# A change to a kernel

A Trainium2 kernel in Tile. Each change is traced through the code before it is run; then its result is given, and at the end why.

## The inputs

From the reference program:

~~~python
D_MODEL = 1024
BATCH = 1
SEQ = 256
DEPTH = 2
DEC_BATCH = 1
DEC_SEQ = 512
PAST_LEN = 128
EPS = 1e-6
ROPE_THETA = 500000.0
HY_WIDTH = 1024
HY_SHORT = 3
HY_EMB = 33
HY_BANDS = (HY_EMB - 1) // 2
HY_FILT_HIDDEN = 64
HY_TARGET = 1e-2
HY_FAST_PCT = 0.3
HY_SLOW_PCT = 1.5
GDN_HEADS = 8
GDN_HEAD_DIM = 128
GDN_WIDTH = GDN_HEADS * GDN_HEAD_DIM
GDN_SHORT = 5
GDN_CHUNK = 64
DIL_PATTERNS = ((128, 1), (512, 4), (2048, 16))
N_DIL = len(DIL_PATTERNS)
DIL_HEADS = 4
DIL_HEAD_DIM = 128
DIL_WIDTH = DIL_HEADS * DIL_HEAD_DIM
DIL_BLOCK = 64
SWA_Q_HEADS = 16
SWA_KV_HEADS = 2
SWA_HEAD_DIM = 64
SWA_WIDTH = SWA_Q_HEADS * SWA_HEAD_DIM
SWA_HALF_WINDOW = 128
SWA_BLOCK = 128
MEM_TOKENS = 256
X_HEADS = 4
X_HEAD_DIM = 128
X_WIDTH = X_HEADS * X_HEAD_DIM
EVEN_IN_WIDTHS = (3 * HY_WIDTH, HY_WIDTH, 3 * GDN_WIDTH, GDN_WIDTH, 2 * GDN_HEADS, 2 * GDN_HEADS, X_WIDTH, X_WIDTH)
EVEN_IN = sum(EVEN_IN_WIDTHS)
EVEN_OUT = HY_WIDTH + GDN_WIDTH + X_WIDTH
~~~

The reference program's inputs, by name, type and shape:

~~~text
x_prompt: float32 [1, 256, 1024]
x_sample: float32 [1, 512, 1024]
mem_prompt: float32 [1, 256, 1024]
mem_sample: float32 [1, 256, 1024]
e_pre_g: float32 [1, 1024]
e_post_g: float32 [1, 1024]
e_w_in: float32 [1, 1024, 9248]
e_w_out: float32 [1, 2560, 1024]
hy_conv_w: float32 [1, 3, 3072]
hy_conv_b: float32 [1, 3072]
hy_filt_w1: float32 [1, 33, 64]
hy_filt_b1: float32 [1, 64]
hy_filt_w2: float32 [1, 64, 64]
hy_filt_b2: float32 [1, 64]
hy_filt_w3: float32 [1, 64, 2048]
hy_freq: float32 [1, 64]
hy_skip: float32 [1, 1024]
gdn_conv_w: float32 [1, 5, 3072]
gdn_A_log: float32 [1, 2, 8]
gdn_dt_bias: float32 [1, 2, 8]
gdn_norm_g: float32 [1, 128]
e_mem_g: float32 [1, 1024]
e_w_mem_kv: float32 [1, 1024, 1024]
o_pre_g: float32 [1, 1024]
o_post_g: float32 [1, 1024]
o_w_in: float32 [1, 1024, 8448]
o_w_out: float32 [1, 2048, 1024]
swa_sink: float32 [1, 16]
o_mem_g: float32 [1, 1024]
o_w_mem_kv: float32 [1, 1024, 1024]
~~~

## The kernel

This version passes the check below. Parts that the changes do not touch are left out, as marked.

~~~python
import math
from contextlib import ExitStack
import numpy as np
import concourse.bass as bass
import concourse.tile as tile
from concourse import mybir
F32 = mybir.dt.float32
F32R = mybir.dt.float32r
I32 = mybir.dt.int32
AF = mybir.ActivationFunctionType
ALU = mybir.AluOpType
AX = mybir.AxisListType
PSUM = bass.MemoryType.PSUM
EPS = 1e-6
T = 768
# ... lines 16 to 21 stand in the diff
V_SKIP = V_HCB + 24
V_GCW = V_SKIP + 8
# ... lines 24 to 45 left out
    on = np.pi * (2 * k + 1) / L
# ... lines 47 to 64 left out
    alt = (0.5 / L) * (1.0 - (-1.0) ** n)
# ... lines 66 to 70 left out
    for _, L in GRP:
# ... lines 72 to 96 left out
    p5, p2 = _perm(512), _perm(256)
# ... lines 98 to 110 left out
    def rope(half, first, rows):
        inv = np.float32(500000.0) ** (-np.arange(half, dtype=np.float32) / np.float32(half))
        ang = inv[:, None].astype(np.float32) * pos[None, :]
        c, s = np.cos(ang), np.sin(ang)
        tab = np.zeros((128, 2, T), np.float32)
        tab[:, 0] = 1.0
        for r in first:
            tab[r:r + half, 0], tab[r + half:r + 2 * half, 0] = c, c
            tab[r:r + half, 1], tab[r + half:r + 2 * half, 1] = -s, s
        return tab[:rows]
# ... lines 121 to 124 left out
    cm = np.stack([a <= b, a > b, a >= b, a < b, a == b, np.ones((128, 128), bool)], 1).astype(np.float32)
    f5, g5, a5 = _dft(512)
    f2, g2, a2 = _dft(256)
    emb, dec = _filter_consts()
    nm = np.tile(-np.triu(np.ones((32, 32), np.float32), 1), (4, 1))
    return dict(cm=np.ascontiguousarray(cm), nmask=np.ascontiguousarray(nm), f5=f5, g5=g5, f2=f2, g2=g2,
                alt=np.concatenate([a5, a2], 1), emb=emb, dec=dec, **_odd_consts())
def _pack(inputs):
# ... lines 133 to 147 left out
    order = []
# ... lines 149 to 163 left out
    r2 = lambda s: np.arange(s, s + 256)
# ... lines 165 to 173 left out
    o["wok"] = _chunks(z["o_w_mem_kv"][0], [r(128 * m) for m in range(8)], 128)
    for i, n in ((1, "fw1"), (2, "fw2"), (3, "fw3")):
        o[n] = np.ascontiguousarray(z[f"hy_filt_w{i}"][0])
# ... lines 177 to 183 stand in the diff
        self.tc, self.nc, self.a, self.outs, self.dbg = tc, tc.nc, a, outs, dbg
    def mark(self, label):
        if "marks" in self.dbg:
            n = self.nc.cur_bb.bb.instructions[-1].name
            self.dbg["marks"].append((label, int(n.split("-")[1]) + 1))
    def split(self, hi, lo, src, lo_eng=None):
# ... lines 190 to 198 stand in the diff
            self.split(whl[:, 0], whl[:, 1], raw)
        return whl
    def mm3(self, ps, whl, m0, rhs_hi, rhs_lo, k, first, last, spans):
        mm = self.nc.tensor.matmul
        wh, wl = (whl[:, i, k, m0:m0 + ps.shape[0]] for i in range(2))
        for s, e in spans:
            mm(ps[:, s:e], wh, rhs_hi[:, s:e], start=first, stop=False)
        for s, e in spans:
            mm(ps[:, s:e], wh, rhs_lo[:, s:e], start=False, stop=False)
        for s, e in spans:
            mm(ps[:, s:e], wl, rhs_hi[:, s:e], start=False, stop=last)
    def proj(self, whl, m0=0):
        ps = self.pp.tile([128, 1024], F32, tag="pp", name="pp")[:, :T]
# ... lines 212 to 214 left out
    def bank(self):
        return self.pb.tile([128, 512], F32, tag="pb", name="pb")
    def rstd_from(self, pool, st, n):
        nc = self.nc
        r = pool.tile([128, n], F32, tag="rstd", name="rstd", bufs=1)
# ... lines 220 to 247 stand in the diff
            t = pool.tile([128, n], F32, tag=f"{tag}{k}", name="ld", bufs=1)
            self.nc.sync.dma_start(out=t, in_=src)
            out.append(t)
        return out
    def vec(self, i):
        return self.vecs[:, i:i + 1]
# ... lines 254 to 259 left out
        for _ in range(3):
# ... lines 261 to 264 left out
    def silu2(self, pool, out, src):
        nc = self.nc
        t = pool.tile([128, T], F32, tag=self.thtag, name="th", bufs=self.thbufs)
        nc.scalar.activation(out=t, in_=src, func=AF.Tanh, scale=0.5)
        nc.vector.scalar_tensor_tensor(out=out, in0=t, scalar=1.0, in1=src, op0=ALU.add, op1=ALU.mult)
# ... lines 270 to 307 stand in the diff
        mm = nc.tensor.matmul
        pw = self.pp.tile([128, 1024], F32, tag="pp", name="pp")[:32, :T]
# ... lines 310 to 313 left out
        ps = self.bank()
# ... lines 315 to 318 left out
        beta = p.tile([128, TT, 16], F32, tag="beta", name="beta")
# ... lines 320 to 335 left out
        ex = p.tile([128, 6, TT, 8], F32, tag="gex", name="gex")
# ... lines 337 to 340 left out
        self.g, self.beta, self.gex, self.gneg = g, beta, ex, neg
    def conv(self, out, ps, taps, tile_ix, width, bias=None):
# ... lines 343 to 365 left out
    def gdn_decay(self, p, h):
        nc = self.nc
        self.mark("g.E%d" % h)
        E = []
        for d in range(2):
            e = p.tile([128, TT, 128], F32, tag="E", name="E", bufs=2)
            nc.gpsimd.tensor_tensor(out=e, in0=self.cm[:, None, 2 * d, :].to_broadcast([128, TT, 128]),
                                    in1=self.g[:, :, 8 * d + h, None].to_broadcast([128, TT, 128]), op=ALU.mult)
            for t0, n in ((0, 4), (4, 2)):
                pt = self.bank()
                o = pt[:, :128 * n].rearrange("p (t d) -> p t d", t=n)
# ... lines 377 to 384 stand in the diff
        for i, nm in enumerate(("q", "k", "v")):
            w = self.wload(we[n0 + i], self.wp, 128)
# ... lines 387 to 394 left out
            self.silu2(p, dst, acc)
        w = self.wload(we[n0 + 3], self.wp, 128)
        ps = self.proj(w)
# ... lines 398 to 404 stand in the diff
        kt = p.tile([128, TT, 128], F32, tag="kt", name="kt", bufs=2)
        nv = p.tile([128, TT, 128], F32, tag="nv", name="nv", bufs=2)
        ss = p.tile([128, 2, TT], F32, tag="ss", name="ss", bufs=2)
        rs = p.tile([128, 2, TT], F32, tag="rs", name="rs", bufs=2)
        for which in range(2):
            sqs = p.tile([128, TT, 128], F32, tag="vs", name="sqs")
            for t0, n in ((0, 4), (4, 2)):
                pt = self.bank()
# ... lines 413 to 445 stand in the diff
            pt = self.bank()
            for t in range(t0, t0 + 2):
                o = pt[:, 256 * (t - t0):256 * (t - t0) + 256]
# ... lines 449 to 458 stand in the diff
        bd = self.dram.tile([4, 2 * TT, 32, 32], F32, tag="bd", name="bd", bufs=2)
        for b in range(4):
            q = slice(32 * b, 32 * b + 32)
# ... lines 462 to 469 left out
        return dict(kq=kq, sg=sg, kt=kt, nv=nv, rs=rs, ed=ed, A=A, Pm=Pm)
# ... lines 471 to 495 left out
    def gdn_back(self, p, h, kq, sg, kt, nv, rs, ed, A, Pm):
        nc = self.nc
        mm = nc.tensor.matmul
        TTN = self.TTN[h % 2]
        self.mark("g.lev%d" % h)
        for d in range(2):
# ... lines 502 to 533 left out
            ps = self.bank()
# ... lines 535 to 540 stand in the diff
        for d in range(2):
            seqs.append((d, [0, 1, 2, 3] if d == 0 else [3, 2, 1, 0]))
            seqs.append((d, [4, 5] if d == 0 else [5, 4]))
        S = {}
        seen = set()
        for step in range(4):
            for si, (d, seq) in enumerate(seqs):
# ... lines 548 to 575 left out
                if not last:
# ... lines 577 to 582 left out
                    S[si] = s2
                if t not in seen:
                    nc.scalar.activation(out=o[:, t, :], in_=ps[:, :128], func=AF.Copy)
# ... lines 586 to 591 stand in the diff
        ms = p.tile([128, TT], F32, tag="ms", name="ms", bufs=2)
        nc.vector.tensor_reduce(out=ms, in_=sq, axis=AX.X, op=ALU.add)
# ... lines 594 to 602 left out
        for t0, n in ((0, 4), (4, 2)):
# ... lines 604 to 620 left out
        for i, j, dst in [((1, 2, self.ud[c]), (0, 3, self.xd[c]))[x] for x in halves]:
# ... lines 622 to 638 left out
    def hy_filter(self, p):
        nc, a = self.nc, self.a
        mm = nc.tensor.matmul
        ld = nc.scalar.dma_start
        f5 = p.tile([128, 2, 4, 2, 128], F32, tag="f5", name="f5")
        f2 = p.tile([128, 1, 4, 1, 128], F32, tag="f2", name="f2")
# ... lines 645 to 648 left out
        fb = p.tile([64, 3], F32, tag="fb", name="fb")
# ... lines 650 to 656 stand in the diff
                mm(ps, w, src[:, s:s + 512])
                self.sine(p, dst[:, s:s + 512], ps, fb[:, i:i + 1], fb[:, 2:3], 512)
        yield
# ... lines 660 to 692 left out
        mm = self.nc.tensor.matmul
# ... lines 694 to 701 left out
    def hy_consts(self, p):
        nc, a = self.nc, self.a
        self.f5 = p.tile([128, 2, 4, 2, 128], F32, tag="f5", name="f5")
        self.g5 = p.tile([128, 4, 2, 257], F32, tag="g5", name="g5")
        self.f2 = p.tile([128, 1, 4, 1, 128], F32, tag="f2", name="f2")
        self.g2 = p.tile([128, 4, 1, 129], F32, tag="g2", name="g2")
        self.alt = p.tile([1, 386], F32, tag="alt", name="alt")
        for t, n in ((self.f5, "f5"), (self.f2, "f2"), (self.g5, "g5"), (self.g2, "g2"), (self.alt, "alt")):
            nc.sync.dma_start(out=t, in_=a[n])
    def hy_fwd(self, p, c):
# ... lines 712 to 731 left out
        Y = p.tile([128, 3, 2, 2, 128], F32, tag="Y", name="Y", bufs=2)
# ... lines 733 to 748 left out
    def hy_inv(self, p, c, u, xg, Y, P12):
        nc = self.nc
        mm = nc.tensor.matmul
        self.mark("hyconv")
        pp = self.pp.tile([128, 1024], F32, tag="pp", name="pp")
        pS, pA = pp[:, :512], pp[:, 512:]
        for g, s, n, at, dc in ((self.g5, 0, 257, lambda pair, m: (pair, m), 0), (self.g2, 257, 129, lambda pair, m: (2, pair), 1)):
            nk = 2 if dc == 0 else 1
            for ps, ts in ((pS, ((0, 0, 0), (1, 1, 1))), (pA, ((2, 0, 1), (3, 1, 0)))):
                o = ps[:, s:s + n]
                mms = []
                for ty, pair, cs in ts:
                    for m in range(nk):
                        bk, x = at(pair, m)
                        mms.append((Y[:, bk, x, cs], g[:, ty, m, :]))
                if ts[0][0] == 0:
                    mms.append((P12[dc], self.alt[:, s:s + n]))
                for i, (l, r) in enumerate(mms):
                    mm(o, l, r, start=i == 0, stop=i == len(mms) - 1)
        sa = p.tile([128, 386], F32, tag="sa", name="sa")
        nc.scalar.activation(out=sa, in_=pA[:, :386], func=AF.Copy)
        yc = p.tile([128, T], F32, tag="yc", name="yc")
        for (g0, L), s in zip(GRP, (0, 257)):
            h = L // 2
            nc.vector.tensor_tensor(out=yc[:, g0:g0 + h], in0=pS[:, s + 1:s + h + 1], in1=sa[:, s + 1:s + h + 1], op=ALU.add)
            nc.vector.tensor_tensor(out=yc[:, g0 + h:g0 + L][:, ::-1], in0=pS[:, s:s + h], in1=sa[:, s:s + h], op=ALU.subtract)
        nc.vector.scalar_tensor_tensor(out=yc, in0=u, scalar=self.vec(V_SKIP + c), in1=yc, op0=ALU.mult, op1=ALU.add)
        nc.vector.scalar_tensor_tensor(out=yc, in0=yc, scalar=0.5, in1=xg, op0=ALU.mult, op1=ALU.mult)
        (nc.gpsimd if c == 7 else nc.scalar).dma_start(out=self.y[c], in_=yc)
    def xattn_head(self, p, h, projs, kd, vd, y0):
        nc = self.nc
        mm = nc.tensor.matmul
# ... lines 781 to 788 left out
        sg = p.tile([128, T], F32, tag="xsg", name="xsg", bufs=xb)
        self.silu2(p, sg, projs(h, 1))
        yield
        def scores(t0):
# ... lines 793 to 799 left out
            nc.vector.tensor_reduce(out=nm, in_=ps.rearrange("p (a b) -> p a b", a=2), axis=AX.X, op=ALU.max, negate=True)
            pr = p.tile([128, 2, 256], F32, tag="xp", name="xp", bufs=2)
            for i in range(2):
# ... lines 803 to 809 stand in the diff
            if t0 in (0, 4):
                pt = p.tile([128, 2, 4, 128], F32, tag="xpt", name="xpt", bufs=2)
            nxt = scores(t0 + 2) if t0 < 4 else None
# ... lines 813 to 823 left out
            for m in range(2):
                mm(po.rearrange("p (a b) -> p a b", a=n), v[:, m0 + m, :], pt[:, m, :n], start=m == 0, stop=m == 1)
            cs = slice(g0, g0 + 128 * n)
# ... lines 827 to 880 stand in the diff
        for t2 in range(3):
            ps = self.pp.tile([128, 1024], F32, tag="pp", name="pp")
# ... lines 883 to 891 left out
            self.nc.scalar.activation(out=out[:, 2 * t2:2 * t2 + 2], in_=v, func=AF.Copy)
    def rope(self, p, out, ps, tab, half, rows):
        nc = self.nc
# ... lines 895 to 907 stand in the diff
    @staticmethod
# ... lines 909 to 915 left out
        self.rc = p.tile([32, 2, T], F32, tag="rc", name="rc")
# ... lines 917 to 932 left out
    def dil_qk(self, p, h, out):
        for g in range(3):
# ... lines 935 to 941 stand in the diff
        nc = self.nc
        mm = nc.tensor.matmul
        sc = 128 ** -0.5
        c0 = 128 * (h % 2)
        def scores(t):
# ... lines 947 to 967 left out
            den = p.tile([128, 1], F32, tag="cden", name="cden", bufs=3)
            nc.vector.tensor_scalar_mul(mx[:, 0:1], mx[:, 1:2], -1.0)
# ... lines 970 to 976 stand in the diff
            nxt = scores(t + 1) if t < 5 else None
            sm, keys = pend
            nk = len(keys)
# ... lines 980 to 1008 left out
        t = p.tile([128, T], F32, tag="tmp", name="dt", bufs=4)
# ... lines 1010 to 1013 left out
        t = p.tile([128, T], F32, tag="tmp", name="dt", bufs=4)
        nc.scalar.activation(out=t, in_=self.proj_o(w, 128), func=AF.Copy)
        self.v = p.tile([128, TT, 128], F32, tag="dv", name="dv")
        for t0, n in ((0, 4), (4, 2)):
# ... lines 1018 to 1027 left out
            t = p.tile([128, T], F32, tag="tmp", name="dt", bufs=4)
# ... lines 1029 to 1034 left out
        sg = p.tile([128, 2, T], F32, tag="dsg", name="dsg", bufs=2)
# ... lines 1036 to 1039 left out
    def swa_attn(self, p, quad, q, sg):
        nc = self.nc
        mm = nc.tensor.matmul
        khl, v = self.khl, self.v
        sink = self.rows[:, 32 + 4 * quad:36 + 4 * quad]
        def scores(t):
# ... lines 1046 to 1065 left out
            for i in range(4):
                nc.scalar.activation(out=sm[:, i, :n], in_=sm[:, i, :n], func=AF.Exp, bias=mx[:, i:i + 1], accum_out=den[:, i:i + 1])
# ... lines 1068 to 1074 stand in the diff
            nxt = scores(t + 1) if t < 5 else None
            sm, k0, nk = pend
            pt = p.tile([128, 3, 4, 128], F32, tag="dpt", name="dpt", bufs=2)
# ... lines 1078 to 1092 left out
            nc.vector.tensor_tensor(out=sg[:, :, ts], in0=po.rearrange("p (a b) -> p a b", a=2), in1=sg[:, :, ts], op=ALU.mult)
            pend = nxt
# ... lines 1095 to 1113 stand in the diff
    with ExitStack() as ctx:
        P = lambda name, **kw: ctx.enter_context(tc.tile_pool(name=name, **kw))
        k = K(tc, a, outs, dbg)
        k.odd = False
        cst = P("cst", bufs=1)
        k.dram = P("dram", bufs=1, space=bass.MemoryType.DRAM)
        k.pp = P("pp", bufs=2, space=PSUM)
        k.pb = P("pb", bufs=4, space=PSUM)
        k.cm = cst.tile([128, 6, 128], F32, name="cm")
# ... lines 1123 to 1126 left out
        k.rows = cst.tile([128, 48], F32, name="rows")
# ... lines 1128 to 1136 left out
        rp = lambda name, bufs, **kw: tc.tile_pool(name=name, bufs=bufs, reuse_waits="tile", **kw)
        k.thtag, k.thbufs = "th", 2
        with ExitStack() as gd:
            we = gd.enter_context(ExitStack())
            wp = we.enter_context(rp("we", 2, side="right"))
            k.wp = wp
            kvs = [tuple(k.dram.tile([128, 4, 512], F32, name=n + t) for n in ("kd", "vd")) for t in "eo"]
# ... lines 1144 to 1172 stand in the diff
            k.gdn_init(p)
            st = {}
            def front(i):
# ... lines 1176 to 1179 left out
                if i == 0:
                    k.mark("gates")
# ... lines 1182 to 1223 stand in the diff
            vs, sg, qk = [], [], [[] for _ in range(4)]
            for _ in chain(k.dil_qk(p, 0, qk[0]), k.dil_v(p, 0, vs), k.dil_gate(p, 0, sg)):
# ... lines 1226 to 1233 left out
        with rp("pd", 1) as p:
# ... lines 1235 to 1253 left out
            for _ in chain(*xs[2:]):
                pass
        wo.close()
# ... lines 1257 to 1265 stand in the diff
    arrays = _pack(inputs)
    nc = _bacc.Bacc("TRN2", target_bir_lowering=False, num_devices=1)
# ... lines 1268 to 1276 left out
~~~

## The check

Each version is built for the chip and then run in the instruction-level simulator with its race detector on. The run must end, and the outputs must be finite and agree with the reference within bounds. A version can fail by a data race, a semaphore race, a deadlock, NaN or inf, wrong values, a read of memory that it has not written, or a refusal by the build. The simulator fills memory that was never written with NaN and refuses most reads of bytes that still belong to an earlier tile. Tile gives a tile its slot at its first write; tiles of one tag take their slots in the order in which the code first writes them, while other ready work may be reordered; a deadlock over slots is found when the kernel is built.

## Change 1, to the kernel above

~~~diff
--- before.py
+++ after.py
@@ -16,6 +16,7 @@
 GRP = ((0, 512), (512, 256))
 TT = 6
 NH = 8
+SPAN = ((0, 512), (512, 768))
 V_EPRE, V_EPOST, V_EMEM, V_OPRE, V_OPOST, V_OMEM = 0, 8, 16, 24, 32, 40
 V_HCW = 48
 V_HCB = V_HCW + 72
@@ -177,7 +178,7 @@
     o["fb"] = np.ascontiguousarray(np.stack([z["hy_filt_b1"][0], z["hy_filt_b2"][0], z["hy_freq"][0]], 1))
     o.update(_consts())
     return o
-ORDER = "F0 X0 F1 U0 B0 X1 F2 U1 B1 X2 F3 U2 B2 X3 F4 U3 B3 X4 F5 U4 B4 X5 F6 U5 B5 F7 X6 B6 U6 X7 B7 U7"
+ORDER = "F0 X0 F1 U0 B0 X1 F2 U1 B1 X2 F3 U2 B2 X3 F4 U3 B3 X4 F5 U4 B4 X5 F6 U5 B5 F7 X6 B6 U6 B7 X7 U7"
 class K:
     def __init__(self, tc, a, outs, dbg):
         self.lo_eng = None
@@ -190,9 +191,9 @@
         nc = self.nc
         nc.scalar.activation(out=hi, in_=src, func=AF.Copy)
         (lo_eng or self.lo_eng or nc.vector).tensor_tensor(out=lo, in0=src, in1=hi.bitcast(F32), op=ALU.subtract)
-    def wload(self, src, pool, width, nk=8, tag="w", bufs=None, n=0):
-        nc = self.nc
-        with self.tc.high_priority(offset=400):
+    def wload(self, src, pool, width, nk=8, tag="w", bufs=None, ahead=400):
+        nc = self.nc
+        with self.tc.high_priority(offset=ahead):
             raw = pool.tile([128, nk, width], F32, tag=tag + "r", name=tag + "r", bufs=bufs and bufs[0])
             nc.sync.dma_start(out=raw, in_=src)
             whl = pool.tile([128, 2, nk, width], F32R, tag=tag, name=tag, bufs=bufs and bufs[1])
@@ -220,28 +221,28 @@
         nc.scalar.activation(out=r, in_=st[:, :n], func=AF.Ln, scale=1.0 / 1024, bias=self.eps)
         nc.scalar.activation(out=r, in_=r, func=AF.Exp, scale=-0.5)
         return r
-    def stats(self, pool, src, n, rpool=None, bufs=2):
-        nc = self.nc
-        st = self.pp.tile([128, 1024], F32, tag="pp", name="pp")[:, :T]
+    def stats(self, pool, src, n, rpool=None, bufs=2, alt=True, bank=False):
+        nc = self.nc
+        st = self.bank() if bank else self.pp.tile([128, 1024], F32, tag="pp", name="pp")[:, :T]
+        acc = []
         for k in range(8):
-            sq = pool.tile([128, T], F32, tag="sq", name="sq", bufs=bufs)[:, :n]
+            sq = pool.tile([128, T if k > 1 else n], F32, tag="sq" if k > 1 else f"sq{k}", name="sq", bufs=bufs if k > 1 else 1)[:, :n]
             nc.scalar.activation(out=sq, in_=src[k], func=AF.Square)
+            if k < 2:
+                acc.append(sq)
+            else:
+                (nc.gpsimd if alt and k % 2 else nc.vector).tensor_tensor(out=acc[k % 2], in0=acc[k % 2], in1=sq, op=ALU.add)
+        for i in range(2):
             for s in range(0, n, 512):
                 e = min(s + 512, n)
-                nc.tensor.matmul(st[:, s:e], self.cm[:, 5, :], sq[:, s:e], start=k == 0, stop=k == 7)
+                nc.tensor.matmul(st[:, s:e], self.cm[:, 5, :], acc[i][:, s:e], start=i == 0, stop=i == 1)
         return self.rstd_from(rpool or pool, st, n)
-    def norm_split(self, pool, src, rstd, v0, dst, hi_tag, lo_tag, n):
-        nc = self.nc
-        his, los = [], []
+    def norm_split(self, pool, src, rstd, v0, dst, n, tmp=("nt", 2)):
+        nc = self.nc
         for k in range(8):
-            t = pool.tile([128, T], F32, tag="nt", name="nt", bufs=2)[:, :n]
+            t = pool.tile([128, T], F32, tag=tmp[0], name="nt", bufs=tmp[1])[:, :n]
             nc.vector.scalar_tensor_tensor(out=t, in0=src[k], scalar=self.vec(v0 + k), in1=rstd, op0=ALU.mult, op1=ALU.mult)
-            hi = dst.tile([128, n], F32R, tag=f"{hi_tag}{k}", name="hi", bufs=1)
-            lo = dst.tile([128, n], F32R, tag=f"{lo_tag}{k}", name="lo", bufs=1)
-            self.split(hi, lo, t, nc.gpsimd if self.odd and k % 2 else None)
-            his.append(hi)
-            los.append(lo)
-        return his, los
+            self.split(dst[0][k], dst[1][k], t, nc.gpsimd if self.odd and k % 2 else None)
     def load8(self, pool, tag, n, srcs):
         out = []
         for k, src in enumerate(srcs):
@@ -270,38 +271,50 @@
     def transpose(self, out, in_):
         p = in_.shape[0]
         self.nc.tensor.transpose(out, in_, self.ident[:p, :p])
-    def memkv(self, p, layers):
-        nc = self.nc
-        rstd = None
-        for wk, v0, tag, kd, vd in layers:
-            mem = self.load8(p, "ml", 512, [self.a["memT"][:, k] for k in range(8)])
-            if rstd is None:
-                rstd = self.stats(p, mem, 512)
-            mh, ml = self.norm_split(p, mem, rstd, v0, p, "mh", "ml", 512)
+    def memkv(self, p, wk, v0, kd, vd, first):
+        nc = self.nc
+        if first:
+            with self.tc.high_priority(offset=1000):
+                mem = self.load8(p, "ml", 512, [self.a["memT"][:, k] for k in range(8)])
+            rstd = self.stats(p, mem, 512, alt=False)
+            nc.sync.dma_start(out=self.md_rstd, in_=rstd)
+        else:
+            rstd = p.tile([128, 512], F32, tag="rstd", name="rstd")
+            nc.sync.dma_start(out=rstd, in_=self.md_rstd)
+            mem = [None] * 8
+        mh, ml = [], []
+        for k in range(8):
+            t = p.tile([128, 512], F32, tag="nt", name="nt", bufs=2)
+            if not first:
+                nc.sync.dma_start(out=t, in_=self.a["memT"][:, k])
+            nc.vector.scalar_tensor_tensor(out=t, in0=mem[k] if first else t, scalar=self.vec(v0 + k), in1=rstd, op0=ALU.mult, op1=ALU.mult)
+            mh.append(p.tile([128, 512], F32R, tag=f"mh{k}", name="mh"))
+            ml.append(p.tile([128, 512], F32R, tag=f"ml{k}", name="ml"))
+            self.split(mh[k], ml[k], t, nc.gpsimd if k % 2 else nc.vector)
+        yield
+        for h in range(4):
+            w = self.wload(wk[h], self.wp, 128, ahead=0 if first and h < 2 else 400)
+            ps = self.pp.tile([128, 1024], F32, tag="pp", name="pp")[:, :T]
+            for k in range(8):
+                self.mm3(ps, w, 0, mh[k], ml[k], k, k == 0, k == 7, ((0, 512),))
+            s = p.tile([128, 512], F32, tag="ms", name="ms", bufs=2)
+            nc.scalar.activation(out=s, in_=ps[:, :512], func=AF.Copy)
+            nc.sync.dma_start(out=kd[:, h, :], in_=s)
             yield
-            for h in range(4):
-                w = self.wload(wk[h], self.wp, 128)
-                ps = self.pp.tile([128, 1024], F32, tag="pp", name="pp")[:, :T]
-                for k in range(8):
-                    self.mm3(ps, w, 0, mh[k], ml[k], k, k == 0, k == 7, ((0, 512),))
-                s = p.tile([128, 512], F32, tag="ms", name="ms", bufs=2)
-                nc.scalar.activation(out=s, in_=ps[:, :512], func=AF.Copy)
-                nc.sync.dma_start(out=kd[:, h, :], in_=s)
-                yield
-            for h in range(4):
-                w = self.wload(wk[4 + h], self.wp, 128)
-                ps = self.pp.tile([128, 1024], F32, tag="pp", name="pp")[:, :T]
-                for k in range(8):
-                    self.mm3(ps, w, 0, mh[k], ml[k], k, k == 0, k == 7, ((0, 512),))
-                s = p.tile([128, 512], F32, tag="ms", name="ms", bufs=2)
-                nc.scalar.activation(out=s, in_=ps[:, :512], func=AF.Copy)
-                pt = self.bank()
-                for i in range(4):
-                    self.transpose(pt[:, 128 * i:128 * i + 128], s[:, 128 * i:128 * i + 128])
-                s2 = p.tile([128, 4, 128], F32, tag="ms2", name="ms2", bufs=2)
-                nc.vector.tensor_copy(s2, pt.rearrange("p (i d) -> p i d", i=4))
-                nc.sync.dma_start(out=vd[:, :, 128 * h:128 * h + 128], in_=s2)
-                yield
+        for h in range(4):
+            w = self.wload(wk[4 + h], self.wp, 128)
+            ps = self.pp.tile([128, 1024], F32, tag="pp", name="pp")[:, :T]
+            for k in range(8):
+                self.mm3(ps, w, 0, mh[k], ml[k], k, k == 0, k == 7, ((0, 512),))
+            s = p.tile([128, 512], F32, tag="ms", name="ms", bufs=2)
+            nc.scalar.activation(out=s, in_=ps[:, :512], func=AF.Copy)
+            pt = self.bank()
+            for i in range(4):
+                self.transpose(pt[:, 128 * i:128 * i + 128], s[:, 128 * i:128 * i + 128])
+            s2 = p.tile([128, 4, 128], F32, tag="ms2", name="ms2", bufs=1)
+            nc.vector.tensor_copy(s2, pt.rearrange("p (i d) -> p i d", i=4))
+            nc.sync.dma_start(out=vd[:, :, 128 * h:128 * h + 128], in_=s2)
+            yield
     def gdn_gates(self, p):
         nc, a = self.nc, self.a
         w = self.wload(a["wba"][0], p, 32, tag="wb", bufs=(1, 1))
@@ -377,8 +390,11 @@
                 nc.tensor.matmul(o, self.cmr[:, 2], self.cmr[:, None, d].to_broadcast([128, n, 128]), start=True, stop=False)
                 nc.tensor.matmul(o, self.cm[:, 2 * d + 1, :], e[:, t0:t0 + n, :], start=False, stop=True)
                 nc.scalar.activation(out=e[:, t0:t0 + n, :], in_=o, func=AF.Exp)
+            nc.gpsimd.tensor_tensor(out=e, in0=e, in1=self.beta[:, :, 8 * d + h, None].to_broadcast([128, TT, 128]), op=ALU.mult)
             E.append(e)
-        return E
+        A = p.tile([128, TT, 128], F32, tag="A", name="A", bufs=2)
+        nc.gpsimd.tensor_tensor(out=A, in0=E[0], in1=E[1], op=ALU.add)
+        return E, A
     def gdn_proj(self, p, h, n0):
         we = self.a["we"]
         kq = p.tile([128, 2, T], F32, tag="kq", name="kq", bufs=3)
@@ -398,7 +414,7 @@
         sg = p.tile([128, T], F32, tag="sg", name="sg", bufs=2)
         self.silu2(p, sg, ps)
         return kq, vT, sg
-    def gdn_front(self, p, h, E, kq, vT, sg):
+    def gdn_front(self, p, h, E, A, kq, vT, sg):
         nc = self.nc
         mm = nc.tensor.matmul
         self.mark("g.tr%d" % h)
@@ -413,33 +429,27 @@
                 for t in range(n):
                     self.transpose(pt[:, 128 * t:128 * t + 128], kq[:, which, 128 * (t0 + t):128 * (t0 + t) + 128])
                 v3 = pt[:, :128 * n].rearrange("p (t d) -> p t d", t=n)
+                for t in range(n):
+                    nc.scalar.activation(out=sqs[:, t0 + t, :], in_=v3[:, t], func=AF.Square, accum_out=ss[:, which, t0 + t:t0 + t + 1])
                 if which == 0:
                     nc.scalar.activation(out=kt[:, t0:t0 + n, :], in_=v3, func=AF.Copy)
-                    nc.gpsimd.tensor_tensor(out=sqs[:, t0:t0 + n, :], in0=kt[:, t0:t0 + n, :], in1=kt[:, t0:t0 + n, :], op=ALU.mult)
-                else:
-                    nc.scalar.activation(out=sqs[:, t0:t0 + n, :], in_=v3, func=AF.Square)
-            nc.vector.tensor_reduce(out=ss[:, which, :], in_=sqs, axis=AX.X, op=ALU.add)
         nc.vector.tensor_scalar_add(ss, ss, 4.0 * EPS)
         self.rsqrt(p, ss.rearrange("p a b -> p (a b)"), rs.rearrange("p a b -> p (a b)"), 2 * TT)
         nk = p.tile([128, TT], F32, tag="nk", name="nk", bufs=2)
         nc.vector.scalar_tensor_tensor(out=nk, in0=ss[:, 0, :], scalar=0.5, in1=rs[:, 0, :], op0=ALU.mult, op1=ALU.mult)
         r2 = p.tile([128, TT], F32, tag="r2", name="r2", bufs=2)
         nc.vector.tensor_tensor(out=r2, in0=rs[:, 0, :], in1=rs[:, 0, :], op=ALU.mult)
-        cc = p.tile([128, 2, TT], F32, tag="cc", name="cc", bufs=2)
+        cc = p.tile([128, TT], F32, tag="cc", name="cc", bufs=2)
         ed = p.tile([128, 2, TT], F32, tag="ed", name="ed", bufs=2)
         for d in range(2):
-            nc.vector.tensor_tensor(out=cc[:, d, :], in0=r2, in1=self.beta[:, :, 8 * d + h], op=ALU.mult)
-            nc.vector.tensor_tensor(out=ed[:, d, :], in0=cc[:, d, :], in1=self.gex[:, 3 * d + 1, :, h], op=ALU.mult)
+            nc.vector.tensor_tensor(out=cc, in0=r2, in1=self.beta[:, :, 8 * d + h], op=ALU.mult)
+            nc.vector.tensor_tensor(out=ed[:, d, :], in0=cc, in1=self.gex[:, 3 * d + 1, :, h], op=ALU.mult)
         for t0, n in ((0, 4), (4, 2)):
             pt = self.bank()
             for t in range(n):
                 self.transpose(pt[:, 128 * t:128 * t + 128], vT[:, 128 * (t0 + t):128 * (t0 + t) + 128])
             nc.vector.tensor_tensor(out=nv[:, t0:t0 + n, :], in0=pt[:, :128 * n].rearrange("p (t d) -> p t d", t=n),
                                     in1=nk[:, t0:t0 + n, None].to_broadcast([128, n, 128]), op=ALU.mult)
-        for d in range(2):
-            nc.gpsimd.tensor_tensor(out=E[d], in0=E[d], in1=cc[:, d, :, None].to_broadcast([128, TT, 128]), op=ALU.mult)
-        A = p.tile([128, TT, 128], F32, tag="A", name="A", bufs=2)
-        nc.gpsimd.tensor_tensor(out=A, in0=E[0], in1=E[1], op=ALU.add)
         self.mark("g.AP%d" % h)
         Pm = p.tile([128, 2, TT, 128], F32, tag="P", name="P", bufs=2)
         for t0 in range(0, TT, 2):
@@ -449,10 +459,10 @@
                 ts = slice(128 * t, 128 * t + 128)
                 mm(o.rearrange("p (a b) -> p a b", a=2), kq[:, 0, ts], kq[:, :, ts])
             v = pt.rearrange("p (t a b) -> p t a b", t=2, a=2)
-            s = slice(t0, t0 + 2)
-            nc.vector.tensor_tensor(out=A[:, s], in0=v[:, :, 0], in1=A[:, s], op=ALU.mult)
-            for d in range(2):
-                nc.vector.tensor_tensor(out=Pm[:, d, s], in0=v[:, :, 1], in1=E[d][:, s], op=ALU.mult)
+            for i in range(2):
+                t = t0 + i
+                for o, x, e in ((A[:, t], 0, A[:, t]), (Pm[:, 0, t], 1, E[0][:, t]), (Pm[:, 1, t], 1, E[1][:, t])):
+                    nc.vector.scalar_tensor_tensor(out=o, in0=v[:, i, x], scalar=r2[:, t:t + 1], in1=e, op0=ALU.mult, op1=ALU.mult)
         self.mark("g.gather%d" % h)
         B = self.B[0]
         bt = p.tile([128, 2, TT, 32], F32, tag="bt", name="bt")
@@ -535,6 +545,7 @@
             for t in range(TT):
                 mm(ps[eq, 64 * t:64 * t + 64], x[lq, t, :], tt[lq, t, lq], tile_position=(64 - 64 * eh, 64 * eh))
             nc.scalar.activation(out=tt[eq, :, lq], in_=ps[eq, :384].rearrange("p (t i) -> p t i", t=TT), func=AF.Copy)
+            yield
         self.mark("g.scan%d" % h)
         o = p.tile([128, TT, 128], F32, tag="o", name="o")
         seqs = []
@@ -586,6 +597,7 @@
                     seen.add(t)
                 else:
                     nc.vector.tensor_tensor(out=o[:, t, :], in0=ps[:, :128], in1=o[:, t, :], op=ALU.add)
+                yield
         self.mark("g.out%d" % h)
         sq = p.tile([128, TT, 128], F32, tag="vs", name="sqo")
         nc.gpsimd.tensor_tensor(out=sq, in0=o, in1=o, op=ALU.mult)
@@ -650,7 +662,7 @@
         h1 = p.tile([64, 1536], F32, tag="sd", name="h1")
         hid = p.tile([64, 1536], F32, tag="hid", name="hid")
         for t, n in ((emb, "emb"), (w1, "fw1"), (w2, "fw2"), (fb, "fb"), (w3, "fw3"), (f5, "f5"), (f2, "f2")):
-            ld(out=t, in_=a[n])
+            nc.sync.dma_start(out=t, in_=a[n])
         for src, w, dst, i in ((emb, w1, h1, 0), (h1, w2, hid, 1)):
             for s in range(0, 1536, 512):
                 ps = self.bank()[:64]
@@ -803,7 +815,8 @@
                 nc.scalar.activation(out=pr[:, i], in_=ps[:, 256 * i:256 * i + 256], func=AF.Exp, bias=nm[:, i:i + 1], accum_out=den[:, i:i + 1])
             nc.vector.tensor_scalar_mul(den, den, 2.0)
             nc.vector.reciprocal(den, den)
-            nc.gpsimd.tensor_tensor(out=pr, in0=pr, in1=den[:, :, None].to_broadcast([128, 2, 256]), op=ALU.mult)
+            for i in range(2):
+                nc.vector.tensor_scalar_mul(pr[:, i], pr[:, i], den[:, i:i + 1])
             return pr
         pend = scores(0)
         for t0 in (0, 2, 4):
@@ -827,54 +840,84 @@
             nc.vector.tensor_tensor(out=sg[:, cs], in0=po, in1=sg[:, cs], op=ALU.mult)
             yield
         nc.scalar.dma_start(out=self.y[y0 + h], in_=sg)
-    def outproj(self, p, wp, wsrc, nk, v0, res, order, o):
-        nc = self.nc
+    def outproj(self, p, p0, wp, wsrc, nk, v0, res, order, o, tail):
+        nc = self.nc
+        mm = nc.tensor.matmul
         hn = nk // 4
         acc = p.tile([128, T], F32, tag="oacc", name="oacc")
         yh, yl = {}, {}
         def yload(k):
-            raw = p.tile([128, T], F32, tag="sq", name="yr", bufs=4)
+            raw = p.tile([128, T], F32, tag="sq", name="yr", bufs=3)
             nc.sync.dma_start(out=raw, in_=self.y[k])
-            yh[k] = p.tile([128, T], F32R, tag=f"yh{k}", name="yh")
-            yl[k] = p.tile([128, T], F32R, tag=f"yl{k}", name="yl")
-            self.split(yh[k], yl[k], raw)
+            for g, (s, e) in enumerate(SPAN):
+                pool = (p0, p)[g]
+                yh[k, g] = pool.tile([128, e - s], F32R, tag=f"yh{k}.{g}", name="yh")
+                yl[k, g] = pool.tile([128, e - s], F32R, tag=f"yl{k}.{g}", name="yl")
+                self.split(yh[k, g], yl[k, g], raw[:, s:e])
+        def wtile(m, c):
+            return self.wload(wsrc[m][:, hn * c:hn * c + hn, :], wp, 128, nk=hn, tag="wo", bufs=(2, 4))
+        def mms(ps, w, c, gs):
+            for j in range(hn):
+                i = hn * c + j
+                for x, (wi, y) in enumerate(((0, yh), (0, yl), (1, yh))):
+                    for g in gs:
+                        s, e = SPAN[g]
+                        mm(ps[:, s:e], w[:, wi, j, :], y[order[i], g], start=i == 0 and x == 0, stop=i == nk - 1 and x == 2)
+        def drain(m, ps, s, e):
+            nc.scalar.activation(out=o[:, m, s:e], in_=ps[:, s:e], func=AF.Copy)
+            sq = acc if m == 0 else p.tile([128, T], F32, tag="sq", name="osq", bufs=3)
+            nc.scalar.activation(out=sq[:, s:e], in_=ps[:, s:e], func=AF.Square)
+            return sq
+        def add(sq, s, e):
+            nc.gpsimd.tensor_tensor(out=acc[:, s:e], in0=acc[:, s:e], in1=sq[:, s:e], op=ALU.add)
+        keep = []
         for m in range(8):
+            whole = m < 8 - tail
             ps = self.pp.tile([128, 1024], F32, tag="pp", name="pp")[:, :T]
-            for half in range(4):
-                w = self.wload(wsrc[m][:, hn * half:hn * half + hn, :], wp, 128, nk=hn, tag="wo", bufs=(3, 5))
+            for c in range(4):
+                w = wtile(m, c)
                 if m == 0:
                     for j in range(hn):
-                        yload(order[hn * half + j])
-                for j in range(hn):
-                    i = hn * half + j
-                    k = order[i]
-                    self.mm3(ps, w, 0, yh[k], yl[k], j, i == 0, i == nk - 1, ((0, 512), (512, 768)))
-            nc.scalar.activation(out=o[:, m], in_=ps, func=AF.Copy)
-            if m == 0:
-                nc.scalar.activation(out=acc, in_=ps, func=AF.Square)
-                continue
-            sq = p.tile([128, T], F32, tag="sq", name="osq", bufs=4)
-            nc.scalar.activation(out=sq, in_=ps, func=AF.Square)
-            if m < 7:
-                nc.gpsimd.tensor_tensor(out=acc, in0=acc, in1=sq, op=ALU.add)
-        xr = []
-        for m in range(8):
-            xr.append(p.tile([128, T], F32, tag=f"yl{order[m]}", name="xr"))
-            nc.sync.dma_start(out=xr[m], in_=res[m])
-        st = self.pp.tile([128, 1024], F32, tag="pp", name="pp")[:, :T]
-        for src in (acc, sq):
-            for s, e in ((0, 512), (512, 768)):
-                nc.tensor.matmul(st[:, s:e], self.cm[:, 5, :], src[:, s:e], start=src is acc, stop=src is sq)
-        rstd = self.rstd_from(p, st, T)
-        for m in range(8):
-            nc.vector.scalar_tensor_tensor(out=o[:, m], in0=o[:, m], scalar=self.vec(v0 + m), in1=rstd, op0=ALU.mult, op1=ALU.mult)
-            (nc.gpsimd if m % 2 else nc.vector).tensor_tensor(out=o[:, m], in0=o[:, m], in1=xr[m], op=ALU.add)
+                        yload(order[hn * c + j])
+                mms(ps, w, c, (0, 1) if whole else (0,))
+                if m == 7:
+                    keep.append(w)
+            s, e = (0, T) if whole else SPAN[0]
+            sq = drain(m, ps, s, e)
+            if 0 < m < 7:
+                add(sq, s, e)
+        for g, (s, e) in enumerate(SPAN):
+            xr = []
+            def xload(m):
+                xr.append(p.tile([128, e - s], F32, tag="xr", name="xr", bufs=3))
+                nc.sync.dma_start(out=xr[m], in_=res[m][:, s:e])
+            for m in range(3):
+                xload(m)
+            for m in range(7, 7 - tail, -1) if g == 1 else ():
+                ps = self.pp.tile([128, 1024], F32, tag="pp", name="pp")[:, :T]
+                for c in range(4):
+                    mms(ps, keep[c] if m == 7 else wtile(m, c), c, (1,))
+                    yield
+                sq = drain(m, ps, s, e)
+                if m > 8 - tail:
+                    add(sq, s, e)
+            st = self.bank()[:, :e - s]
+            for src in (acc, sq):
+                mm(st, self.cm[:, 5, :], src[:, s:e], start=src is acc, stop=src is sq)
+            rstd = self.rstd_from(p, st, e - s)
+            for m in range(8):
+                nc.vector.scalar_tensor_tensor(out=o[:, m, s:e], in0=o[:, m, s:e], scalar=self.vec(v0 + m), in1=rstd, op0=ALU.mult, op1=ALU.mult)
+                (nc.gpsimd if m % 2 else nc.vector).tensor_tensor(out=o[:, m, s:e], in0=o[:, m, s:e], in1=xr[m], op=ALU.add)
+                if m < 5:
+                    xload(m + 3)
+            yield
     def wload_o(self, src):
-        return [self.wload(src[:, 4 * i:4 * i + 4, :], self.wp, 256, nk=4, tag="w", bufs=(3, 4)) for i in range(2)]
-    def proj_o(self, whl, m0):
+        return [self.wload(src[:, 4 * i:4 * i + 4, :], self.wp, 256, nk=4, tag="w", bufs=(2, 4)) for i in range(2)]
+    def proj_o(self, whl, m0, split=False):
         ps = self.pp.tile([128, 1024], F32, tag="pp", name="pp")
-        for k in range(8):
-            self.mm3(ps, whl[k // 4], m0, self.hhi[k], self.hlo[k], k % 4, k == 0, k == 7, ((0, 512), (512, 768)))
+        for spans in (SPAN[:1], SPAN[1:]) if split else (SPAN,):
+            for k in range(8):
+                self.mm3(ps, whl[k // 4], m0, self.hhi[k], self.hlo[k], k % 4, k == 0, k == 7, spans)
         return ps[:, :T]
     def proj_tok(self, whl, sel, out):
         mm = self.nc.tensor.matmul
@@ -895,13 +938,13 @@
         mask = list(range(half, 2 * half)) + list(range(half)) + list(range(2 * half, 32))
         sw = p.tile([128, T], F32, tag="tmp", name="sw", bufs=4 if rows == 128 else 3)[:rows]
         nc.vector.stream_shuffle(out=sw, in_=ps[:rows], mask=mask)
-        nc.gpsimd.tensor_tensor(out=sw, in0=sw, in1=tab[:, 1], op=ALU.mult)
+        nc.vector.tensor_tensor(out=sw, in0=sw, in1=tab[:, 1], op=ALU.mult)
         if rows == 128:
             nc.vector.tensor_tensor(out=out, in0=ps, in1=tab[:, 0], op=ALU.mult)
         else:
             nc.scalar.activation(out=out, in_=ps, func=AF.Copy)
             nc.vector.tensor_tensor(out=out[:rows], in0=ps[:rows], in1=tab[:, 0], op=ALU.mult)
-        nc.gpsimd.tensor_tensor(out=out[:rows], in0=out[:rows], in1=sw, op=ALU.add)
+        nc.vector.tensor_tensor(out=out[:rows], in0=out[:rows], in1=sw, op=ALU.add)
     @staticmethod
     def psel(x, t):
         return x[:, t:512:4] if t < 4 else x[:, 508 + t:768:2]
@@ -935,7 +978,7 @@
             w = self.wload_o(self.a["wqk"][3 * h + g])
             qk = p.tile([128, 2, T], F32, tag="cqk", name="cqk", bufs=5)
             for i in range(2):
-                self.rope(p, qk[:, i], self.proj_o(w, 128 * i), self.rc, 16, 32)
+                self.rope(p, qk[:, i], self.proj_o(w, 128 * i, h == 0 and g == 0), self.rc, 16, 32)
                 yield
             out.append(qk)
     def dil_attn(self, p, h, qk, vs, sg):
@@ -970,7 +1013,7 @@
             nc.scalar.activation(out=sm[:, :n], in_=sm[:, :n], func=AF.Exp, bias=mx[:, 0:1], accum_out=den)
             nc.vector.tensor_scalar_mul(den, den, 2.0)
             nc.vector.reciprocal(den, den)
-            nc.gpsimd.tensor_scalar(out=sm[:, :n], in0=sm[:, :n], scalar1=den, scalar2=None, op0=ALU.mult)
+            nc.vector.tensor_scalar_mul(sm[:, :n], sm[:, :n], den)
             return sm, keys
         pend = scores(0)
         for t in range(TT):
@@ -1068,7 +1111,8 @@
             nc.vector.tensor_tensor(out=den, in0=den, in1=es, op=ALU.add)
             nc.vector.tensor_scalar_mul(den, den, 2.0)
             nc.vector.reciprocal(den, den)
-            nc.gpsimd.tensor_tensor(out=sm[:, :, :n], in0=sm[:, :, :n], in1=den[:, :, None].to_broadcast([128, 4, n]), op=ALU.mult)
+            for i in range(4):
+                nc.vector.tensor_scalar_mul(sm[:, i, :n], sm[:, i, :n], den[:, i:i + 1])
             return sm, k0, k1 - k0
         pend = scores(0)
         for t in range(TT):
@@ -1095,19 +1139,27 @@
             yield
         for c in range(2):
             nc.scalar.dma_start(out=self.y[4 + 2 * quad + c], in_=sg[:, c])
-def weave(a, na, b=(), nb=0):
+def weave(a, na, b=(), nb=0, drain=True):
     a, b, done = iter(a), iter(b), 0
     for i in range(na):
         next(a, None)
         while done < nb * (i + 1) // na:
             next(b, None)
             done += 1
-    for g in (a, b):
+    for g in (a, b) if drain else (a,):
         for _ in g:
             pass
 def chain(*gens):
     for g in gens:
         yield from g
+def marked(k, label, *gens):
+    it = chain(*gens)
+    k.mark(label)
+    for _ in it:
+        yield
+        k.mark(label)
+FA = 1
+MA, MW, NP, TE, TO = 1, 9, 9, 3, 2
 def trunk(tc, a, outs, dbg=None):
     nc = tc.nc
     dbg = dbg or {}
@@ -1144,29 +1196,24 @@
             with rp("fi", 1) as pf:
                 filt = k.hy_filter(pf)
                 with rp("mk", 1) as pm, rp("n0", 1) as p:
-                    mkv = k.memkv(pm, [(a["wek"], V_EMEM, "e", *kvs[0]), (a["wok"], V_OMEM, "o", *kvs[1])])
+                    k.md_rstd = k.dram.tile([128, 512], F32, name="mrs")
+                    mkv = k.memkv(pm, a["wek"], V_EMEM, *kvs[0], True)
                     k.mark("memkv")
                     next(mkv)
-                    k.mark("hyfilt")
-                    next(filt)
-                    next(filt)
                     k.mark("norm0")
                     x = k.load8(wp, "hlo", T, [a["xT"][i] for i in range(8)])
                     rstd = k.stats(pm, x, T, p)
-                    k.hhi, k.hlo = k.norm_split(pm, x, rstd, V_EPRE, wp, "hhi", "hlo", T)
+                    k.hhi, k.hlo = [[wp.tile([128, T], F32R, tag=f"{n}{i}", name=n, bufs=1) for i in range(8)] for n in ("hhi", "hlo")]
+                    k.norm_split(pm, x, rstd, V_EPRE, (k.hhi, k.hlo), T)
                     for n, _ in enumerate(mkv):
-                        k.mark("hyfilt")
-                        if n % 2 == 1:
-                            next(filt, None)
+                        if n == FA:
+                            k.mark("hyfilt")
+                            next(filt)
                         k.mark("memkv")
                 with rp("pxe", 1) as p:
-                    k.mark("xattn_e")
                     xe = lambda h, i: k.proj(k.wload(a["we"][64 + 2 * h + i], wp, 128))
-                    for h in range(4):
-                        for _ in k.xattn_head(p, h, xe, *kvs[0], 16):
-                            pass
-            p = gd.enter_context(ExitStack())
-            p1 = p
+                    weave(marked(k, "xattn_e", *(k.xattn_head(p, h, xe, *kvs[0], 16) for h in range(4))), 16, marked(k, "hyfilt", filt), 8)
+            p1 = gd.enter_context(ExitStack())
             p = p1.enter_context(rp("p1", 1))
             k.thtag, k.thbufs = "cv", 2
             k.lo_eng = nc.gpsimd
@@ -1182,42 +1229,73 @@
                     k.gdn_gates(p)
                 if i == 0:
                     E = k.gdn_decay(p, 0)
-                st[i] = k.gdn_front(p, i, E, *g)
+                st[i] = k.gdn_front(p, i, *E, *g)
                 k.gdn_inv(p, i)
             def hy(c, halves=(0, 1)):
                 k.mark("hproj")
                 k.hy_proj(p, c, 32 + 4 * c, halves)
-            back = lambda i: k.gdn_back(p, i, **st.pop(i))
+            def back(i):
+                for _ in k.gdn_back(p, i, **st.pop(i)):
+                    pass
             do = lambda order: [{"F": front, "B": back, "U": lambda c: hy(c, (0,)), "X": lambda c: hy(c, (1,))}[ch[0]](int(ch[1])) for ch in order.split()]
             do(ORDER)
             we.close()
-            p2 = gd.enter_context(rp("p2", 1, side="right"))
-            k.mark("hyconv")
-            k.hy_consts(p2)
-            f = k.hy_fwd(p2, 0)
-            for c in range(1, 9):
-                f2 = k.hy_fwd(p2, c) if c < 8 else None
-                k.hy_inv(p2, *f)
-                f = f2
+            hc = gd.enter_context(ExitStack())
+            p2 = hc.enter_context(rp("p2", 1, side="right"))
+            def hyconv():
+                k.mark("hyconv")
+                k.hy_consts(p2)
+                f = k.hy_fwd(p2, 0)
+                yield
+                for c in range(1, 9):
+                    k.mark("hyconv")
+                    f2 = k.hy_fwd(p2, c) if c < 8 else None
+                    k.hy_inv(p2, *f)
+                    f = f2
+                    yield
+            hyc = hyconv()
+            p1.close()
+            wp = gd.enter_context(rp("owe", 2))
+            pb = gd.enter_context(rp("bd", 1))
+            with rp("mk2", 1) as pm, rp("mw", 2) as k.wp:
+                mkv = marked(k, "memkv", k.memkv(pm, a["wok"], V_OMEM, *kvs[1], False))
+                next(mkv)
+                for _ in range(MA):
+                    next(mkv)
+                weave(hyc, 9, mkv, MW - MA)
             k.thtag, k.thbufs = "th", 2
             k.lo_eng = None
-        with rp("bd", 1) as pb:
+            hc.close()
             o = pb.tile([128, 8, T], F32, name="o8")
-            with rp("owe", 2) as wp, rp("oe", 1) as p:
+            x1d = dbg["x1"] if "x1" in dbg else k.dram.tile([8, 128, T], F32, name="x1d")
+            wo = ctx.enter_context(ExitStack())
+            k.hhi, k.hlo = [[None] * 8 for _ in range(2)]
+            with rp("oe1", 1) as p:
+                oe0 = ExitStack()
                 k.mark("out_e")
-                k.outproj(p, wp, a["weo"], 20, V_EPOST, a["xT"], list(range(8, 20)) + list(range(8)), o)
-                x1d = dbg["x1"] if "x1" in dbg else k.dram.tile([8, 128, T], F32, name="x1d")
-                for m in range(8):
-                    nc.scalar.dma_start(out=x1d[m], in_=o[:, m])
-                k.mark("norm1")
-                rstd = k.stats(p, [o[:, i] for i in range(8)], T, pb, 4)
+                op = k.outproj(p, oe0.enter_context(rp("oe0", 1)), wp, a["weo"], 20, V_EPOST, a["xT"], list(range(8, 20)) + list(range(8)), o, TE)
+                next(op)
+                oe0.close()
+                k.odd = True
+                hh = wo.enter_context(rp("hh", 1, side="right"))
+                hs = [[hh.tile([128, T], F32R, tag=f"{n}{i}", name=n) for i in range(8)] for n in ("hhi", "hlo")]
+                k.hhi, k.hlo = hs
+                def norm1(g):
+                    k.mark("norm1")
+                    s, e = SPAN[g]
+                    src = [o[:, i, s:e] for i in range(8)]
+                    rstd = k.stats(p, src, e - s, bank=True, bufs=3)
+                    k.norm_split(p, src, rstd, V_OPRE, [[h[:, s:e] for h in x] for x in hs], e - s, ("sq", 3))
+                    for m in range(8):
+                        nc.scalar.dma_start(out=x1d[m][:, s:e], in_=o[:, m, s:e])
+                    k.mark("out_e")
+                for n, _ in enumerate(op):
+                    if n == NP:
+                        norm1(0)
+                norm1(1)
             k.y = dbg["yo"] if "yo" in dbg else k.dram.tile([16, 128, T], F32, name="yo")
-            k.odd = True
-            wo = ctx.enter_context(ExitStack())
-            wp = wo.enter_context(rp("wo", 2, side="right"))
-            k.wp = wp
-            with rp("n1", 1) as p:
-                k.hhi, k.hlo = k.norm_split(p, [o[:, i] for i in range(8)], rstd, V_OPRE, wp, "hhi", "hlo", T)
+        wp = wo.enter_context(rp("wo", 2, side="right"))
+        k.wp = wp
         with rp("pc", 1) as p:
             k.mark("dil")
             k.dil_consts(p)
@@ -1257,9 +1335,11 @@
         with rp("oo", 1) as p, rp("owo", 2, side="right") as wp:
             k.mark("out_o")
             o = p.tile([128, 8, T], F32, name="o8")
-            k.outproj(p, wp, a["woo"], 16, V_OPOST, x1d, list(range(16)), o)
-            for m in range(8):
-                nc.scalar.dma_start(out=outs[m], in_=o[:, m])
+            for n, _ in enumerate(k.outproj(p, p, wp, a["woo"], 16, V_OPOST, x1d, list(range(16)), o, TO)):
+                if n in (0, 4 * TO + 1):
+                    s, e = SPAN[n > 0]
+                    for m in range(8):
+                        (nc.sync if m % 2 else nc.scalar).dma_start(out=outs[m][:, s:e], in_=o[:, m, s:e])
 def kernel(**inputs):
     import concourse.bacc as _bacc
     from concourse.bass_utils import run_bass_kernel_spmd as _run
~~~

### Trace

1. Hunks in diff order.
- `SPAN` is added. `ORDER` ends `B6 U6 B7 X7 U7`.
- `wload` gets `ahead`.
- `stats` sums squares into tags `sq0`/`sq1`, then runs two ones-matmuls; it may use a `pb` bank. `norm_split` writes given destinations.
- `memkv` handles one layer per call; rstd goes through DRAM tile `mrs`.
- `gdn_decay` multiplies beta into E and makes A. `gdn_front` uses `accum_out` for `ss` and applies r2 per tile. `gdn_back` yields.
- Filter loads move to sync. Softmax scalings and rope adds move to VectorE.
- `outproj` is a generator with halves by SPAN, tags `yh{k}.{g}`, `xr`, `sq` (3) and `wo` (2,4).
- `proj_o` can split spans. `weave`, `marked` and `trunk` are rearranged, with pools `mk2`, `mw`, `oe0`, `oe1`, `hh`.

2. ORDER. X7 and U7 are the two halves of `hy_proj` for c=7. Both still precede `we.close()`, which holds `hhi`/`hlo`. B7 follows F7 in both versions. Closed.

3. `stats`. k=0 and 1 enter `acc`; k=2..7 add into `acc[k % 2]`, so each accumulator holds four squares. The matmuls i=0 (start) and i=1 (stop) give the total. For n=768, spans 0:512 and 512:768 lie in separate banks of a `pp` tile. With `bank=True`, n is 512 or 256, inside 2 KiB. In `pm`, `sq0` is first 512 wide, then 768; a tag is sized to its largest tile. The second `sq0` write needs the first one's matmul done, and that matmul waits on nothing later. Closed.

4. `memkv`, first layer. `load8` fills `ml0..7`; `ml.append(... tag=f"ml{k}")` takes the same single slots. Could `ml[k]` wait on itself? The last reader of `mem[k]` is the `scalar_tensor_tensor` into `t`, before `split` writes `ml[k]`. No cycle. `rstd` [128,512] goes to `mrs`, and the second layer loads it before use. There `t` is written by DMA from `memT` before the in-place product, and `mem[k]` is never evaluated as an operand. Yields are 1+4+4=9: one by `next(mkv)`, one by MA=1, then eight asked for with default None against seven left. Nothing raises. The first-layer enumerate passes n=1, so one `next(filt)` runs; the rest is drained by `weave`, inside `fi`.

5. The even input norm. x lies in tags `hlo0..7`; the destinations reuse them. For k, `t` reads `src[k]`, then `lo` is written to the slot of x[k]. The eight tiles are created early, but slots come at first write, and all `stats` reads precede. Closed.

6. Space in the `mk` phase: `sq0`+`sq1` add 6144 bytes and `ms2` gives back 2048, net +4096. The `fi` contents are partly left out, so the total cannot be formed.

7. GDN algebra. Before: E·(r2·beta), A the sum, then v·A. Now: E·beta, A the sum, then (v·r2[:, t])·A. r2 is indexed by partition and t in both, so the product is equal. `self.beta` is made in `gdn_gates`, called before `gdn_decay(p, 0)`. `v[:, i, x]` is [128,128] in PSUM, the other tensor is SBUF and the scalar an SBUF column: one PSUM tensor input, which is legal. `cc` is rewritten for d=1 after `ed[:, 0]` read it; Tile orders that. `accum_out` covers columns t0+t = 0..5 for both `which`, so all 12 columns of `ss` are written before `tensor_scalar_add`.

8. Slots of A (2). A_i is first written in decay and last read by B_i. F2 comes after B0, F3 after B1, F7 after B5. At most two are live. The decay call for i>0 is in left-out lines; the unpack `*E` fits the printed call. `back` runs its generator to the end.

9. `outproj`, even: hn=5, tail=3. m=0..4 are whole; m=5,6,7 do span 0 only. `acc` in 0:512 gets m=0..6 and `sq` holds m=7. In 512:768 `acc` gets m=0..4, then 7 and 6 (`m > 5`), and `sq` holds m=5. Each half has all eight rows once. Start is at i=0,x=0 and stop at i=19,x=2 per span, and spans are in different banks.

10. Could `keep` deadlock? It holds four `wo` slots, all of them. No `wtile` is called before m=7's second-half matmuls, which use `keep[0..3]`. `wtile(6, 0)` needs the slot of `keep[0]`, whose last reader comes earlier in code and needs only a `pp` slot and `yh.1`. The raised priority does not hand out a slot still held. Closed. `xr`: three loads, then `xload(m + 3)` after xr[m] is read, for m=0..4, reaching 7. Its s, e are the current loop's values.

11. Yields. `next(op)` stops after g=0. Then come 12 weight yields (n=0..11) and a last n=12. `norm1(0)` at n=9 falls inside m=5's accumulation; it takes a `pb` bank and leaves that `pp` tile alone. `sq` use: m=7 and m=6 squares are already added, so three slots are free. `rstd` (one slot) serves g=0, norm1(0), g=1, norm1(1) in turn, each finished before the next. `o[:, :, 0:512]` is final at norm1(0); later drains write only 512:768.

12. Lifetimes. `oe0` holds `yh{k}.0`; after its close only `(1,)` is passed to `mms`, whose tiles are in `oe1`. `hh` is on the right and opens after the close, staying open in `wo` for the odd layer. norm1(0) and norm1(1) together write all 768 columns of hhi/hlo before `proj_o`. The right side is last in, first out: `p2` closed, `hh`, then `wo`. On the left: p1 closed, then `owe`, `bd`, `mk2`/`mw` closed, `oe1`, `oe0`.

13. Space at the even output: oe1 = 40960 (y) + 3072 + 9216 + 6144 + 2048 + 4096 = 65536; oe0 = 81920; owe = 5120 + 20480 = 25600; bd = 24576. Total 197632. Before: 122880+3072+12288+3072 in `oe`, 33280 in `owe`, 27648 in `bd`, 202240 in all. The new sum is smaller, and `hh` (49152) is less than `oe0`. mk2 = 2048+4096+32768+4096+2048 = 45056 and mw = 24576; with owe and bd, 119808 beside p2, whose printed tiles are near 39 KB. Room remains, though p2's other tiles are left out. Odd output: `oo` goes from 141312 to 143360 while `owo` falls from 26624 to 20480.

14. p1 closes before `hyconv` runs. `hy_fwd` takes `p2`, and in SBUF hy_inv reads only p2 tiles, `alt` among them, and `vecs`. The body of `hy_fwd` is partly left out, so a p1 tile there cannot be seen. hyconv yields 9 times, matching weave, and `f` for c=7 is consumed at c=8.

15. Odd output: tail=2, yields n=0, 1..8, 9. Stores are at n=0 and n=4·2+1=9, with SPAN[0] and SPAN[1]. `acc` for 512:768 gets m=0..5 and 7, `sq` m=6. Complete. With p0 = p the tags differ by `.g`.

16. `proj_o` split: bank 0 runs all eight k, then bank 1, each with its own start. The moved VectorE operations have SBUF destinations, and the per-partition scalars are [128,1]. Rope's operands start at partition 0. The GpSimd additions touch only SBUF.

17. Weighing. No certain fault is found. The riskiest access is norm1(0), which writes `hh` over space freed by `oe0` while g=1 is running; `mms(ps, keep[c] if m == 7 else wtile(m, c), c, (1,))` shows that no read of `yh{k}.0` remains. What stays open is space in the `mk` phase, left-out `hy_fwd` lines and `offset=0`. The forecast is a pass.

Verdict before the run: it passes the check (chance of passing: 80 in 100).

### Result

The version passed the check.

## Why change 1 passed

A near version deadlocked:

~~~text
DeadlockException: Deadlock detected!
Tile wo_20121 (needed by I-20122, InstActivation from kernel.py::192) is waiting for a slot of tag 'wo' (without tag= or offset=, a tile's tag is its name) of pool 'owo' (bufs=5); all of that tag's slots are held by wo_19813, wo_19882, wo_19951, wo_20020, wo_20092.
Tile wor_20211 (needed by I-20212, InstDMACopy from kernel.py::198) is waiting for a slot of tag 'wor' (without tag= or offset=, a tile's tag is its name) of pool 'owo' (bufs=3); all of that tag's slots are held by wor_20119, wor_20148, wor_20177.
[cut]
~~~

From that version to this one (the hunks that bear on the fault; 11 others are left out):

~~~diff
--- before.py
+++ after.py
@@ -852,9 +852,9 @@
             for g, (s, e) in enumerate(SPAN):
                 pool = (p0, p)[g]
-                yh[k, g] = pool.tile([128, e - s], F32R, tag=f"yh{k}", name="yh")
-                yl[k, g] = pool.tile([128, e - s], F32R, tag=f"yl{k}", name="yl")
+                yh[k, g] = pool.tile([128, e - s], F32R, tag=f"yh{k}.{g}", name="yh")
+                yl[k, g] = pool.tile([128, e - s], F32R, tag=f"yl{k}.{g}", name="yl")
                 self.split(yh[k, g], yl[k, g], raw[:, s:e])
         def wtile(m, c):
-            return self.wload(wsrc[m][:, hn * c:hn * c + hn, :], wp, 128, nk=hn, tag="wo", bufs=(3, 5))
+            return self.wload(wsrc[m][:, hn * c:hn * c + hn, :], wp, 128, nk=hn, tag="wo", bufs=(2, 4))
         def mms(ps, w, c, gs):
             for j in range(hn):
@@ -1279,14 +1281,17 @@
                 hs = [[hh.tile([128, T], F32R, tag=f"{n}{i}", name=n) for i in range(8)] for n in ("hhi", "hlo")]
                 k.hhi, k.hlo = hs
-                with rp("n1", 1) as pn:
-                    for g, (s, e) in enumerate(SPAN):
-                        k.mark("norm1")
-                        src = [o[:, i, s:e] for i in range(8)]
-                        rstd = k.stats(pn, src, e - s, bank=True)
-                        k.norm_split(pn, src, rstd, V_OPRE, [[h[:, s:e] for h in x] for x in hs], e - s)
-                        for m in range(8):
-                            nc.scalar.dma_start(out=x1d[m][:, s:e], in_=o[:, m, s:e])
-                        k.mark("out_e")
-                        next(op, None)
+                def norm1(g):
+                    k.mark("norm1")
+                    s, e = SPAN[g]
+                    src = [o[:, i, s:e] for i in range(8)]
+                    rstd = k.stats(p, src, e - s, bank=True, bufs=3)
+                    k.norm_split(p, src, rstd, V_OPRE, [[h[:, s:e] for h in x] for x in hs], e - s, ("sq", 3))
+                    for m in range(8):
+                        nc.scalar.dma_start(out=x1d[m][:, s:e], in_=o[:, m, s:e])
+                    k.mark("out_e")
+                for n, _ in enumerate(op):
+                    if n == NP:
+                        norm1(0)
+                norm1(1)
             k.y = dbg["yo"] if "yo" in dbg else k.dram.tile([16, 128, T], F32, name="yo")
         wp = wo.enter_context(rp("wo", 2, side="right"))
~~~

The easiest place to break is the odd output, called as `k.outproj(p, p, wp, a["woo"], ...)`. Both span halves of y then come from one pool with one slot per tag. The line that keeps it right is `yh[k, g] = pool.tile([128, e - s], F32R, tag=f"yh{k}.{g}", name="yh")`, with its `yl` twin.

The near version used `tag=f"yh{k}"`, so `yh[k, 1]` waited for `yh[k, 0]` to be released. `yh[k, 0]` is read by the first-span matmuls of every m up to 7. The m=0 matmuls need `yh[k, 1]` too, and the later ones need `wo` slots, which the m=0 weight tiles hold until the m=0 matmuls have run: a cycle.

The message fits. With hn=4, the held tiles wo_19813, wo_19882, wo_19951 and wo_20020 are 69 apart, as in m=0 where `yload` adds instructions. wo_20092 and the waiting wo_20121 are 29 apart. So likely all four m=0 weight tiles were still held, that is, no weight chunk of m=0 had been read to the end. The printed part of the message, which is cut, names only `wo` and `wor`, so the `yh` link is read from the code. That there is one slot per tag comes from the code's pool sizes.

The even output used two pools, `oe0` and `oe1`, so the same tags did not meet there. The earlier kernel had one full-width tile per k.

On a chip. No chip run of this version is shown, and a pass in the simulator leaves that open.

The trace in hindsight. The forecast was right. Step 15 decided it, in one clause: "With p0 = p the tags differ by `.g`". It closes the very risk that stopped the near version, but does not run out the cycle that equal tags would make. Step 17 ranks `norm1(0)` above it.



The recounted sums hold: 197632 against 202240, 119808, and 143360 with 20480 for the odd output.

The doubts over space in the `mk` phase, a p1 tile inside `hy_fwd`, and `offset=0` rested on left-out lines or unseen builder behaviour. The pass settles them for the check only. Step 8 leaned on a left-out decay call for i>0.

To carry over. When a tile is split into parts that are live together, check every call that passes the same pool for both parts: each part needs its own tag or slot, since a part that is read to the end of the loop blocks the other part, which the first trip needs.
